# A change to a kernel

A Trainium2 kernel in raw Bass. Each change is traced through the code before it is run; then its result is given, and at the end why.

## The inputs

From the reference program:

~~~python
D_MODEL = 2048
BATCH = 1
SEQ = 256
DEPTH = 2
EXPAND = 2
W_MIX = EXPAND * D_MODEL
W_CONV = W_MIX // 2
CONV_GROUPS = 16
CONV_WIDTH = 3
N_RET_HEADS = 8
W_RET = W_MIX - W_CONV
RET_DV = W_RET // N_RET_HEADS
RET_DK = RET_DV // 2
W_QK = N_RET_HEADS * RET_DK
RET_CHUNK = 128
ROPE_THETA = 10000.0
NORM_EPS = 1e-6
W_IN_SPLITS = (W_CONV, W_CONV, W_CONV, W_CONV, W_QK, W_QK, W_RET, W_RET)
W_IN_TOTAL = sum(W_IN_SPLITS)
kernel_name = "hybrid_shortconv_retention_parallel_heads"
_drawn_inputs = setup_inputs
def setup_inputs(seed: int = 0) -> dict:
    key = jax.random.key(seed)
    ks = jax.random.split(key, 12)
    f32 = jnp.float32
    x = jax.random.normal(ks[0], (BATCH, SEQ, D_MODEL), f32)
    c = jax.random.normal(ks[1], (BATCH, D_MODEL), f32)
    offset = jax.random.randint(ks[2], (BATCH, 1), 0, 1024, dtype=jnp.int32)
    positions = jnp.arange(SEQ, dtype=jnp.int32)[None, :] + offset
    norm_pre = 1.0 + 0.05 * jax.random.normal(ks[3], (DEPTH, D_MODEL), f32)
    norm_post = 1.0 + 0.05 * jax.random.normal(ks[4], (DEPTH, D_MODEL), f32)
    w_ada = 0.1 * D_MODEL ** -0.5 * jax.random.normal(ks[5], (DEPTH, D_MODEL, 3 * D_MODEL), f32)
    b_ada = 0.01 * jax.random.normal(ks[6], (DEPTH, 3 * D_MODEL), f32)
    w_in = D_MODEL ** -0.5 * jax.random.normal(ks[7], (DEPTH, D_MODEL, W_IN_TOTAL), f32)
    conv_w = CONV_WIDTH ** -0.5 * jax.random.normal(ks[8], (DEPTH, CONV_WIDTH, W_CONV), f32)
    gn_gain = 1.0 + 0.05 * jax.random.normal(ks[9], (DEPTH, W_RET), f32)
    w_out = W_MIX ** -0.5 * jax.random.normal(ks[10], (DEPTH, W_MIX, D_MODEL), f32)
    return {"x": x, "c": c, "positions": positions, "norm_pre": norm_pre, "norm_post": norm_post,
            "w_ada": w_ada, "b_ada": b_ada, "w_in": w_in, "conv_w": conv_w,
            "gn_gain": gn_gain, "w_out": w_out}
def setup_inputs(seed=0):
    import zlib
    import numpy as np
    out = dict(_drawn_inputs(seed))
    spreads = {}
    factors = {'norm_pre': 6.423, 'norm_post': 8.0, 'b_ada': 3.971, 'gn_gain': 200.0}
    for name, (base, spread) in spreads.items():
        noise = np.random.default_rng([zlib.crc32(name.encode()), seed]).standard_normal(out[name].shape)
        drawn = base * np.exp(spread * noise) if base else spread * noise
        out[name] = __import__('jax').numpy.asarray(drawn.astype(out[name].dtype))
    for name, factor in factors.items():
        out[name] = (out[name] * factor).astype(out[name].dtype)
    return out
~~~

## The kernel

This version passes the check below. Parts that the changes do not touch are left out, as marked.

~~~python
# ... lines 1 to 6 stand in the diff
F32 = mybir.dt.float32
F32R = mybir.dt.float32r
I32 = mybir.dt.int32
ALU = mybir.AluOpType
ACT = mybir.ActivationFunctionType
P = 128
D = 2048
S = 256
LAYERS = 2
KT = D // P
NT = S // P
W_CONV = 2048
HEADS = 8
DK, DV = 128, 256
HALF = DK // 2
W_QK = HEADS * DK
CONV_K = 3
EPS = 1e-6
COL_GB, COL_GC, COL_U, COL_G = 0, W_CONV, 2 * W_CONV, 3 * W_CONV
COL_Q = 4 * W_CONV
COL_V = COL_Q + 2 * W_QK
COL_GR = COL_V + HEADS * DV
BLK = 512
TILES = BLK // P
CK = 4
GROUPS = KT // CK
TURNS = 4
NB = D // BLK
OUT_CH = 2 * D // (CK * P)
SLOTS = 4
RING = 4
COL = 32
QK, VV, GR, GC, UU, GG, GB = range(7)
BLOCKS = 7
BLOCK_COL = {VV: COL_V, GR: COL_GR, GC: COL_GC, UU: COL_U, GG: COL_G, GB: COL_GB}
OUT_ORDER = (0, 1, 2, 4, 5, 6, 7, 3)
# ... lines 43 to 45 left out
def chunk_table():
# ... lines 47 to 51 left out
    for l in range(LAYERS):
# ... lines 53 to 57 left out
        for nb in range(NB):
            for w in range(OUT_CH):
                table.append(Chunk(True, l, nb, 0, w, q, w == 0, w == OUT_CH - 1))
            q += 1
    return table
CH = chunk_table()
# ... lines 64 to 69 stand in the diff
USUAL = Steps_at(rope=5, radd=6, trq=6, qkt=8, v=9, scores=7, p=9, inner=9, stats=11, sgr=13, yn=13, mult=14,
                 tr=14, yrhi=16, yrlo=17, gcopy=17, cu=21, trc=21, y0=23, conv=24, sg=25, gate=29, trg=29,
                 ymul=31, yhi=32, ylo=33)
FIRST = Steps_at(rope=2, radd=3, trq=4, qkt=6, v=3, scores=6, p=8, inner=9, stats=11, sgr=7, yn=13, mult=13,
# ... lines 74 to 90 left out
    for part in (1, 0):
# ... lines 92 to 105 left out
LOADS = load_table()
# ... lines 107 to 109 left out
    for i, (kind, n, _) in enumerate(LOADS):
# ... lines 111 to 114 left out
def build(nc, x, c, positions, norm_pre, norm_post, w_ada, b_ada, w_in, conv_w, gn_gain, w_out,
          consts, decay, out):
    ctx = ExitStack()
    with ctx:
        top = [-(-nc.sbuf_base // 64) * 64]
        def place(name, shape, dt=F32, at=None):
            offset = top[0] if at is None else at
            t = nc.alloc_sbuf_tensor_at(name, shape, dt, offset=offset)
            if at is None:
                size = 4
                for n in shape[1:]:
                    size *= n
                top[0] += -(-size // 32) * 32
            return t, offset
        def sb(name, shape, dt=F32):
            return place(name, shape, dt)[0]
        def sem(name):
# ... lines 132 to 138 stand in the diff
        w_lo = sb("w_lo", [P, RING, 2, BLK], F32R)
        R1, R2, R3 = (sb(f"R{i}", [P, 4, S]) for i in (1, 2, 3))
        R4, at_r4 = place("R4", [P, 4, S])
        v_sb = sb("v_sb", [P, NT, BLK])
# ... lines 143 to 146 left out
        diag = sb("diag", [P, NT, P])
        ident = sb("ident", [P, P + HALF])
        ones = sb("ones", [P, P])
        prm = sb("prm", [P, PRM])
        mod = sb("mod", [P, LAYERS, 2 * KT])
        ga = sb("ga", [P, LAYERS, KT])
        c_silu = sb("c_silu", [P, KT])
        stats = sb("stats", [P, 4, 6])
        mv = sb("mv", [P, 4, 2])
        rs4 = sb("rs4", [P, 4])
# ... lines 157 to 171 stand in the diff
        def tok(t):
            return wide(t).rearrange("p (i n) -> p i n", i=NT)
        def psum(name):
            return ctx.enter_context(nc.psum_tensor(name, [P, NT, BLK], F32))
        Z = [psum("Z0"), psum("Z1")]
        A, B = psum("A"), psum("B")
        def four(t):
            return t[:, :, :].rearrange("p a (q s) -> p (a q) s", q=2)
# ... lines 180 to 185 left out
        s_hi = sem("w_hi_done")
        s_lo = sem("w_lo_done")
        s_pe = sem("half_chunks_multiplied")
# ... lines 189 to 198 left out
        s_ga = sem("scale_gain_done")
        s_gsum = sem("gate_summed")
        s_gp = sem("gate_gain_done")
        s_xsq = sem("x_squared")
        s_var = sem("variance_done")
        s_pow = sem("rstd_done")
        s_diag = sem("rstd_on_diagonals")
        s_xt = sem("x_transposed")
        s_tmp = sem("h_full")
        s_hhi = sem("h_hi_done")
        s_h = sem("h_split")
# ... lines 210 to 212 left out
        s_part = sem("partial_copied")
        s_fin = sem("partial_added")
# ... lines 215 to 228 left out
        s_yrlo = sem("yret_split")
# ... lines 230 to 238 left out
        s_ylo = sem("yconv_split")
        s_o0 = sem("out_first_tile")
        s_sq = sem("o_squared")
        s_og = sem("o_gated")
        s_xn = sem("x_new")
# ... lines 244 to 250 left out
            def then(self, ins):
                ins.then_inc(self.s, 1)
                self.n += 1
            def wait(self):
                self.eng.wait_ge(self.s, self.n)
        def slot_of(n):
            return PLACE["w", n, 0] % SLOTS
        def turn_of(n):
            return [t for t in range(ALL_TURNS) if 0 <= n - base(t) < 40]
        def z_free(q):
            return s_z[q % 2], q // 2 - FRONT // 2 + 1
# ... lines 262 to 265 left out
        def xt_bank(l, g):
            return A if l and g % 2 else B
# ... lines 268 to 283 left out
        def p_buf(t):
            at = part[:, VV, :, :].rearrange("p a s -> p (a s)") if t < 2 else wide(R4)
            return at[:, 0:2 * 3 * P].rearrange("p (h s) -> p h s", h=2)
        def cu_bank(t):
# ... lines 288 to 293 stand in the diff
        def _(sp):
            def rows_of(w, kc):
                return w[kc * CK * P:(kc + 1) * CK * P, :].rearrange("(a p) n -> p a n", p=P)
            for i in range(NT):
                sp.dma_start(xt[:, i, :], x[0, i * P:(i + 1) * P, :]).then_inc(s_x, 16)
            for i, (kind, n, kc) in enumerate(LOADS):
                slot = i % SLOTS
                if i >= SLOTS:
                    was, m, k = LOADS[i - SLOTS]
                    if was == "w":
                        sp.wait_ge(s_lo, 2 * m + 2)
                    elif was == "front":
                        sp.wait_ge(s_front, GROUPS * m + k + 1)
                    else:
                        before = sum(a in ("ada", "gate") for a, _, _ in LOADS[:i - SLOTS])
                        sp.wait_ge(s_adac, before + 1)
                dst = stage[:, slot, :, :]
# ... lines 311 to 322 left out
                else:
# ... lines 324 to 338 left out
                    else:
                        col = BLOCK_COL[ch.b] + ch.j * BLK
# ... lines 341 to 344 left out
                    for t in turn_of(n):
                        if n - base(t) == steps(t).p + 6 and t < ALL_TURNS - 1:
                            sp.wait_ge(s_p, t + 1)
                            sp.dma_start(dec[:, :, :], decay[(t + 1) % TURNS, :, :, :]).then_inc(s_dec, 16)
            for i in range(NT):
                for piece in range(2):
                    sp.wait_ge(s_xn, 4 + 2 * i + piece + 1)
                    cols = slice(piece * D // 2, (piece + 1) * D // 2)
                    sp.dma_start(out[0, i * P:(i + 1) * P, cols], xt[:, i, cols]).then_inc(s_out, 16)
            sp.wait_ge(s_out, 16 * 2 * NT)
        @block.scalar
# ... lines 356 to 396 stand in the diff
                act.dma_start(R1[48 * l:48 * l + 48, 0, 0:P], b_ada[l, :].rearrange("(r q) -> r q", q=P))\
                    .then_inc(s_par, 16)
                act.dma_start(R1[16 * l:16 * l + 16, 1, 0:P], norm_pre[l, :].rearrange("(r q) -> r q", q=P))\
# ... lines 400 to 412 left out
            for i in range(NT):
                N.activation(part[:, 2 * i:2 * i + 2, :, :].rearrange("p a b c -> p (a b c)"), xt[:, i, :], ACT.Square,
                             accum_out=xsq[:, i, 0:1]).then_inc(s_xsq, 1)
            h_full(0, 0)
            for n, ch in enumerate(CH):
                cast(n, 0)
                if 2 <= n < BLOCKS + 2:
                    act.wait_ge(s_pe, 2 * (n - 1))
                    N.copy(part[:, n - 2, :, :], Z[n % 2][:, :, :]).then_inc(s_part, 1)
                if n == AT_IN[0, 0, 0, 2]:
# ... lines 423 to 436 stand in the diff
                for t in turn_of(n):
                    at, s = steps(t), n - base(t)
# ... lines 439 to 445 stand in the diff
                    if s == at.v and t > 0:
                        act.wait_ge(s_pe, z_done(t, VV))
                        act.wait_ge(s_in, t)
                        N.copy(v_sb[:, :, :], z_of(t, VV)).then_inc(taken(t, VV)[0], 1)
                    if s == at.sgr:
                        if t == 0:
                            act.wait_ge(s_fin, 3 * BLOCKS - BLOCKS + GR + 1)
                        else:
                            act.wait_ge(s_pe, z_done(t, GR))
                            act.wait_ge(s_rope, t + 1)
                        N.activation(sgr_buf(t), z_of(t, GR), ACT.Silu).then_inc(taken(t, GR)[0], 1)
                    if s == at.yn:
                        act.wait_ge(s_rs, t + 1)
                        act.wait_ge(s_trq, t + 1)
                        for q in range(4):
                            h, i = divmod(q, 2)
                            ins = N.activation(yn_buf(t)[:, i, h * DV:(h + 1) * DV], B[:, h, i * DV:(i + 1) * DV],
# ... lines 463 to 475 left out
                    if s == at.y0:
# ... lines 477 to 480 left out
                        for e in range(TILES):
                            w = PRM_CW + 48 * (t // TURNS) + KT * (CONV_K - 1) + 4 * (t % TURNS) + e
                            ins = N.activation(R4[:, e, :], cu_bank(t)[:, e, :], ACT.Copy, scale=prm[:, w:w + 1])
                        ins.then_inc(s_y0, 1)
                    if s == at.sg:
                        if t == 0:
                            act.wait_ge(s_fin, 3 * BLOCKS - BLOCKS + GG + 1)
                        else:
                            act.wait_ge(s_pe, z_done(t, GG))
                            act.wait_ge(*taken(t, UU))
                        N.activation(sg_buf(t), z_of(t, GG), ACT.Silu).then_inc(taken(t, GG)[0], 1)
                    if s == at.yhi:
                        act.wait_ge(s_ym, t + 1)
                        N.copy(YC[:, 4 * (t % TURNS):4 * (t % TURNS) + 4, 0:S], R4[:, :, :]).then_inc(s_yhi, 1)
            squares(1, NB - 1)
        @block.vector
        def _(dve):
# ... lines 498 to 507 stand in the diff
                if kc == 0:
                    m, g = count // GROUPS, 0
# ... lines 510 to 514 left out
                for a in range(CK):
                    k = CK * kc + a
                    w = stage[:, i % SLOTS, a, :]
                    if k == 0:
                        ins = V.tensor_scalar(acc[:, :], w, c_silu[:, k:k + 1], None, ALU.mult)
                    else:
                        ins = V.scalar_tensor_tensor(acc[:, :], w, c_silu[:, k:k + 1], acc[:, :],
# ... lines 522 to 525 left out
                    else:
                        ins.then_inc(s_adac, 1)
            def mods(k, l, part_, g, bank):
                dve.wait_ge(s_sum, k + 1)
                cols = slice(part_ * KT + 4 * g, part_ * KT + 4 * g + 4)
# ... lines 531 to 533 left out
            def gains(l, g, count):
                dve.wait_ge(s_mod, count)
# ... lines 536 to 565 stand in the diff
                cols = slice(nb * BLK, (nb + 1) * BLK)
                me.then(V.tensor_tensor(wide(R1)[:, 0:BLK], B[:, 0, :], rows[:, 0, cols], ALU.add))
# ... lines 568 to 582 stand in the diff
                    dve.wait_ge(s_sum, k)
                V.tensor_copy(acc[:, :], A[:, k % 2, :]).then_inc(s_row, 1)
# ... lines 585 to 588 left out
            V.memset(ones[:, :], 1.0).then_inc(s_ones, 1)
            V.memset(c_cols[:, :, :], 0.0).then_inc(s_ones, 1)
            for i, (col, n) in enumerate(((PRM_PRE, 80), (PRM_B, 96), (PRM_CW, 96))):
                dve.wait_ge(s_tp, i + 1)
# ... lines 593 to 601 stand in the diff
            front_mods(1)
            h_split(0, 0, 0)
            ada_seen = 0
            for n, ch in enumerate(CH):
# ... lines 606 to 608 left out
                if n - 2 >= BLOCKS and n - 2 < FRONT:
                    was = CH[n - 2]
                    dve.wait_ge(s_pe, 2 * (n - 1))
                    if was.g == 1:
                        dve.wait_ge(s_part, was.b + 1)
                    else:
# ... lines 615 to 628 stand in the diff
                        front_row(k)
                    if ch.b == 4:
                        front_mods(k)
                    if ch.b == 5:
                        front_row(k + 1)
                    if ch.b == 6:
# ... lines 635 to 641 stand in the diff
                    if at_n - GROUPS <= n < at_n:
                        ada_chunk(("ada", m, n - at_n + GROUPS), n - at_n + GROUPS, ada_seen)
# ... lines 644 to 648 left out
                            gains(1, g, 2 * GROUPS + m + 1)
                if ch.out and GATE_FROM <= ch.g < GATE_FROM + GROUPS:
# ... lines 651 to 657 stand in the diff
                    at, s = steps(t), n - base(t)
                    if s == at.rope:
                        every = [tab[:, :, :].rearrange("p i (o f) -> p i o f", o=1).broadcast_to([P, NT, 8, HALF])
                                 for tab in (cos_t, sin_t)]
                        z = z_of(t, QK).rearrange("p i (o f) -> p i o f", f=HALF)
                        r1, r2 = (tok(r).rearrange("p i (o f) -> p i o f", f=HALF) for r in (R1, R2))
# ... lines 664 to 670 stand in the diff
                        V.tensor_tensor(r1, z, every[0], ALU.mult)
                        V.tensor_tensor(r2, z, every[1], ALU.mult).then_inc(taken(t, QK)[0], 1)
                    if s == at.radd:
                        r1, r2 = (wide(r).rearrange("p (o e f) -> p o e f", e=2, f=HALF) for r in (R1, R2))
                        dve.wait_ge(*taken(t, QK))
                        V.tensor_tensor(r1[:, :, 0, :], r1[:, :, 0, :], r2[:, :, 1, :], ALU.subtract)
                        V.tensor_tensor(r1[:, :, 1, :], r1[:, :, 1, :], r2[:, :, 0, :], ALU.add).then_inc(s_rope, 1)
                    if s == at.p:
# ... lines 679 to 682 left out
                        for h in range(2):
                            V.tensor_tensor(p_buf(t)[:, h, 0:S], A[:, h, 0:S], dec[:, h, :], ALU.mult)
                            ins = V.tensor_tensor(p_buf(t)[:, h, S:S + P], A[:, h, S:S + P], dec[:, h, 0:P], ALU.mult)
# ... lines 686 to 727 left out
                    if s == at.gate:
                        if t == 0:
                            dve.wait_ge(s_fin, 3 * BLOCKS - BLOCKS + GB + 1)
                        else:
                            dve.wait_ge(s_pe, z_done(t, GB))
                            dve.wait_ge(s_trc, t + 1)
                        dve.wait_ge(*taken(t, GG))
                        V.tensor_tensor(gate_buf(t), z_of(t, GB), sg_buf(t), ALU.mult).then_inc(taken(t, GB)[0], 1)
                    if s == at.ymul:
                        dve.wait_ge(s_trg, t + 1)
                        dve.wait_ge(s_cv, t + 1)
                        V.tensor_tensor(R4[:, :, :], gate_bank(t), R4[:, :, :], ALU.mult).then_inc(s_ym, 1)
                    if s == at.ylo:
                        dve.wait_ge(s_yhi, t + 1)
# ... lines 742 to 748 stand in the diff
            me = Chain(pool, s_pd)
# ... lines 750 to 760 stand in the diff
            step(G.tensor_copy(pos_f[:, :], pos_i[:, :]))
            for i in range(NT):
                step(G.tensor_scalar(ang[:, i * HALF:(i + 1) * HALF], ident[:, P:P + HALF], pos_f[:, i:i + 1], None,
# ... lines 764 to 785 left out
            for t in range(ALL_TURNS):
# ... lines 787 to 790 left out
                me.wait()
                me.then(G.tensor_tensor(rs4[:, :], rs4[:, :], mhalf[:, :], ALU.pow))
                me.then(G.tensor_scalar(nb4[:, :], mv[:, :, 0], -1.0, None, ALU.mult))
# ... lines 794 to 837 stand in the diff
                if kc == 0 and k >= 2:
                    pe.wait_ge(s_mod, k - 1)
                for a in range(CK):
                    ins = T.matmul(A[COL * a:COL * (a + 1), k % 2, :], c_cols[:, CK * kc + a, :],
                                   stage[:, i % SLOTS, a, :], start=kc == 0, stop=kc == GROUPS - 1)
                ins.then_inc(s_front, 1)
            def over_partitions(bank):
                for t in range(TILES):
# ... lines 846 to 856 stand in the diff
                for e in range(4):
                    for i in range(NT):
                        ins = T.transpose(dst[:, e, i * P:(i + 1) * P], src[:, i, e * P:(e + 1) * P], I)
                return ins
            pe.wait_ge(s_par, 16 * 10)
            for i, n in enumerate((80, 96, 96)):
                src = (1, 0, 2)[i]
                T.transpose((Z[0], Z[0], Z[1])[i][:, i % 2, 0:n], R1[0:n, src, 0:P], ident[0:n, 0:n]).then_inc(s_tp, 1)
            pe.wait_ge(s_cs, 2)
            for k in range(2):
                for kc in range(GROUPS):
                    front_chunk(k, kc)
# ... lines 869 to 902 stand in the diff
                        pe.wait_ge(s_mod, 2 * GROUPS + m)
                        t, s = max((t, n - base(t)) for t in turn_of(n))
# ... lines 905 to 908 left out
                        else:
                            pe.wait_ge(s_yrlo, t + 1)
                        over_partitions(A[:, 0, :])
                if ch.out and ch.g == GATE_SUM:
                    m = NB * ch.l + ch.j
                    pe.wait_ge(s_adac, GROUPS * (2 * GROUPS + m + 1))
                    pe.wait_ge(s_cv, TURNS * (ch.l + 1))
                    if m:
                        pe.wait_ge(s_gp, m)
                    T.matmul(B[:, 0, :], ones[:, :], acc[:, :], start=True, stop=True).then_inc(s_gsum, 1)
                for t in turn_of(n):
                    at, s = steps(t), n - base(t)
# ... lines 921 to 932 stand in the diff
                        if t:
                            pe.wait_ge(s_ym if t > 1 else s_cv, t)
                        pe.wait_ge(s_mod, 2 * GROUPS + sum(m_at + 2 <= n for m_at in ADA_SUM))
                        for h in range(2):
                            q, k = R3[:, h, :], R3[:, 2 + h, :]
                            T.matmul(A[:, h, 0:S], k[:, 0:P], q, start=True, stop=True)
                            ins = T.matmul(A[:, h, S:S + P], k[:, P:S], q[:, P:S], start=True, stop=True)
                        ins.then_inc(s_sc, 1)
# ... lines 941 to 1001 left out
~~~

## The check

Each version is built for the chip and then run in the instruction-level simulator with its race detector on. The run must end, and the outputs must be finite and agree with the reference within bounds. A version can fail by a data race, a semaphore race, a deadlock, NaN or inf, wrong values, a read of memory that it has not written, or a refusal by the build. The simulator fills memory that was never written with NaN and refuses most reads of bytes that still belong to an earlier tile.

## Change 1, to the kernel above

~~~diff
--- before.py
+++ after.py
@@ -1,6 +1,7 @@
 import math
 from collections import namedtuple
 from contextlib import ExitStack
+from itertools import chain
 import numpy as np
 import concourse.bass as bass
 from concourse import mybir
@@ -64,6 +65,17 @@
 AT_IN = {(c.l, c.j, c.b, c.g): n for n, c in enumerate(CH) if not c.out}
 AT_OUT = {(c.l, c.j, c.g): n for n, c in enumerate(CH) if c.out}
 FRONT = GROUPS * BLOCKS
+NEXT = AT_IN[1, 0, 0, 0]
+BY_TILES = [(AT_OUT[l, NB - 1, OUT_CH - 2], AT_OUT[l, NB - 1, OUT_CH - 1]) for l in range(LAYERS)] + [(NEXT, NEXT + 1)]
+IN_RING = [(n, h) for n in range(len(CH)) if n != NEXT for h in range(2)]
+RING_NO = {nh: u for u, nh in enumerate(IN_RING)}
+UNITS = [(0, g, half, None) for g in range(GROUPS) for half in range(2)]
+UNITS += [(1, g, None, i) for i in range(NT) for g in range(2)]
+UNITS += [(1, g, half, None) for g in range(2, GROUPS) for half in range(2)]
+UNIT = {u: k for k, u in enumerate(UNITS)}
+COLUMNS = [(0, g, None) for g in range(GROUPS)] + [(1, g, i) for i in range(NT) for g in range(2)]
+COLUMNS += [(1, g, None) for g in range(2, GROUPS)]
+COLUMN = {u: k for k, u in enumerate(COLUMNS)}
 FRONT_AFTER = [2, 2, 2, 2, 1, 1, 1] + [2, 1, 1, 1, 1, 1, 1] + [2, 1, 1, 1, 0, 0, 0] + [0] * BLOCKS
 Steps_at = namedtuple("Steps_at", "rope radd trq qkt v scores p inner stats sgr yn mult tr yrhi yrlo"
                       " gcopy cu trc y0 conv sg gate trg ymul yhi ylo")
@@ -132,7 +144,7 @@
             return ctx.enter_context(nc.semaphore(name))
         H, at_h = place("H", [P, KT, 2 * S], F32R)
         YC, at_yc = place("YC", [P, KT, 2 * S], F32R)
-        YR = sb("YR", [P, KT, 2 * S], F32R)
+        YR, at_yr = place("YR", [P, KT, 2 * S], F32R)
         xt = sb("xt", [P, NT, D])
         stage = sb("stage", [P, SLOTS, CK, BLK])
         w_hi = sb("w_hi", [P, RING, 2, BLK], F32R)
@@ -157,15 +169,17 @@
         nb4 = sb("nb4", [P, 4])
         ssq = sb("ssq", [P, NT, NB])
         xsq = sb("xsq", [P, NT, 2])
-        var2 = sb("var2", [P, NT])
-        rs2 = sb("rs2", [P, NT])
+        var2 = sb("var2", [P, 2 * NT])
+        rs2 = sb("rs2", [P, 2 * NT])
         mhalf = sb("mhalf", [P, 4])
         pos_i = sb("pos_i", [P, NT], I32)
         pos_f = sb("pos_f", [P, NT])
         assert top[0] <= nc.sbuf_usable_end, top
-        og, _ = place("og", [P, NT, D], F32, at_h)
-        rows, _ = place("rows", [P, 2, D], F32, at_h + 4 * NT * D)
+        rows, _ = place("rows", [P, 2, D], F32, at_h)
+        og, _ = place("og", [P, NT, D], F32, at_h + 4 * 2 * D)
         part, _ = place("part", [P, BLOCKS, NT, BLK], F32, at_yc)
+        next_hi, _ = place("next_hi", [P, 2, 2, BLK], F32R, at_yr)
+        next_lo, _ = place("next_lo", [P, 2, 2, BLK], F32R, at_yr + 4 * 4 * BLK)
         c_cols, _ = place("c_cols", [P, KT, COL], F32, at_r4)
         def wide(t):
             return t[:, :, :].rearrange("p a s -> p (a s)")
@@ -288,6 +302,24 @@
             return four(A if t == 0 else B)
         def gate_bank(t):
             return four(B if t == 0 else A)
+        def w_bufs(n, h):
+            if n == NEXT:
+                return next_hi[:, h, :, :], next_lo[:, h, :, :]
+            u = RING_NO[n, h] % RING
+            return w_hi[:, u, :, :], w_lo[:, u, :, :]
+        def w_free(n, h):
+            if n == NEXT:
+                return 2 * (AT_OUT[0, NB - 1, OUT_ORDER.index(GROUPS + 1)] + 1)
+            if RING_NO[n, h] < RING:
+                return 0
+            m, k = IN_RING[RING_NO[n, h] - RING]
+            return 2 * m + k + 1
+        def unit_tiles(half):
+            return range(4) if half is None else range(2 * half, 2 * half + 2)
+        def tokens(i):
+            return slice(0, S) if i is None else slice(i * P, (i + 1) * P)
+        def group_units(l, g):
+            return max(k for k, u in enumerate(UNITS) if u[0:2] == (l, g)) + 1
         def tmp_buf(g):
             return (R1, R3)[g % 2]
         @block.sync
@@ -356,41 +388,47 @@
         def _(act):
             N = nc.scalar
             def cast(n, h):
-                u = 2 * n + h
                 if h == 0:
                     act.wait_ge(s_stage[slot_of(n)], STAGED[PLACE["w", n, 0]])
-                if u >= RING:
-                    act.wait_ge(s_pe, u - RING + 1)
-                N.copy(w_hi[:, u % RING, :, :], stage[:, slot_of(n), 2 * h:2 * h + 2, :]).then_inc(s_hi, 1)
+                if w_free(n, h):
+                    act.wait_ge(s_pe, w_free(n, h))
+                N.copy(w_bufs(n, h)[0], stage[:, slot_of(n), 2 * h:2 * h + 2, :]).then_inc(s_hi, 1)
+            def h_unit(l, g, half, i):
+                act.wait_ge(s_ga, GROUPS * l + g + 1)
+                act.wait_ge(s_xt, COLUMN[l, g, i] + 1)
+                if GROUPS * l + g >= 2:
+                    before = GROUPS * l + g - 2
+                    act.wait_ge(s_h, group_units(before // GROUPS, before % GROUPS))
+                for t in unit_tiles(half):
+                    k = 4 * g + t
+                    src = xt_bank(l, g)[:, :, t * P:(t + 1) * P]
+                    dst = tmp_buf(g)[:, t, :].rearrange("p (i n) -> p i n", i=NT)
+                    if i is not None:
+                        src, dst = src[:, i, :], dst[:, i, :]
+                    ins = N.activation(dst, src, ACT.Identity, bias=mod[:, l, k:k + 1], scale=ga[:, l, k:k + 1])
+                ins.then_inc(s_tmp, 1)
             def h_full(l, g):
                 for half in range(2):
-                    if half == 0:
-                        act.wait_ge(s_ga, GROUPS * l + g + 1)
-                        act.wait_ge(s_xt, GROUPS * l + g + 1)
-                        if GROUPS * l + g >= 2:
-                            act.wait_ge(s_h, 2 * (GROUPS * l + g - 1))
-                    for t in range(2 * half, 2 * half + 2):
-                        k = 4 * g + t
-                        N.activation(tmp_buf(g)[:, t, :], four(xt_bank(l, g))[:, t, :], ACT.Identity,
-                                     bias=mod[:, l, k:k + 1], scale=ga[:, l, k:k + 1]).then_inc(s_tmp, 1)
+                    h_unit(l, g, half, None)
+            def square(l, nb, i):
+                if i == 0:
+                    act.wait_ge(s_o0, NB * l + nb + 1)
+                else:
+                    act.wait_ge(s_pe, 2 * (AT_OUT[l, nb, OUT_CH - 1] + 1))
+                if l + nb:
+                    act.wait_ge(s_sq, 2 * (NB * l + nb - 1) + i + 1)
+                zz = Z[CH[AT_OUT[l, nb, 0]].q % 2]
+                N.activation(tok(R3)[:, i, :], zz[:, i, :], ACT.Square,
+                             accum_out=ssq[:, i, nb:nb + 1]).then_inc(s_sq, 1)
             def squares(l, nb):
                 for i in range(NT):
-                    if i == 0:
-                        act.wait_ge(s_o0, NB * l + nb + 1)
-                    else:
-                        act.wait_ge(s_pe, 2 * (AT_OUT[l, nb, OUT_CH - 1] + 1))
-                        if l + nb:
-                            act.wait_ge(s_sq, 2 * (NB * l + nb))
-                    zz = Z[CH[AT_OUT[l, nb, 0]].q % 2]
-                    N.activation(tok(R3)[:, i, :], zz[:, i, :], ACT.Square,
-                                 accum_out=ssq[:, i, nb:nb + 1]).then_inc(s_sq, 1)
-            def x_squares(l):
-                for i in range(NT):
-                    for piece in range(2):
-                        act.wait_ge(s_xn, 4 * l + 2 * i + piece + 1)
-                        junk = ((R2, R3), (R4, v_sb))[i][piece]
-                        N.activation(wide(junk), xt[:, i, piece * D // 2:(piece + 1) * D // 2], ACT.Square,
-                                     accum_out=xsq[:, i, piece:piece + 1]).then_inc(s_xsq, 1)
+                    square(l, nb, i)
+            def x_squares(i):
+                for piece in range(2):
+                    act.wait_ge(s_xn, 2 * i + piece + 1)
+                    junk = wide((R2, R4)[piece]) if i == 0 else part[:, piece, :, :].rearrange("p a s -> p (a s)")
+                    N.activation(junk, xt[:, i, piece * D // 2:(piece + 1) * D // 2], ACT.Square,
+                                 accum_out=xsq[:, i, piece:piece + 1]).then_inc(s_xsq, 1)
             act.dma_start(ident[:, :], consts).then_inc(s_par, 16)
             act.dma_start(R1[64:80, 1, 0:P], c[0, :].rearrange("(r q) -> r q", q=P)).then_inc(s_par, 16)
             for l in range(LAYERS):
@@ -423,14 +461,21 @@
                     act.wait_ge(s_ang, 1)
                     N.activation(sin_t[:, :, :], wide(R2)[:, 0:NT * HALF], ACT.Sin).then_inc(s_sin, 1)
                     N.activation(cos_t[:, :, :], wide(R2)[:, 0:NT * HALF], ACT.Sin, scale=0.5).then_inc(s_sin, 1)
-                if n == AT_IN[1, 0, 0, 1]:
-                    squares(0, NB - 1)
+                if n == NEXT + 1:
                     x_squares(0)
-                    h_full(1, 0)
+                    square(0, NB - 1, 1)
                 cast(n, 1)
+                if n == NEXT:
+                    square(0, NB - 1, 0)
+                if n == NEXT + 1:
+                    for g in range(2):
+                        h_unit(1, g, None, 0)
+                    x_squares(1)
+                    for g in range(2):
+                        h_unit(1, g, None, 1)
                 if n < FRONT and ch.b == BLOCKS - 1 and ch.g < GROUPS - 1:
                     h_full(0, ch.g + 1)
-                if ch.l == 1 and not ch.out and ch.j == 0 and ch.b == QK and ch.g > 0:
+                if ch.l == 1 and not ch.out and ch.j == 0 and ch.b == QK and ch.g > 1:
                     h_full(1, ch.g)
                 if ch.out and ch.g == 1 and ch.j > 0:
                     squares(ch.l, ch.j - 1)
@@ -439,7 +484,7 @@
                     if s == at.qkt:
                         act.wait_ge(s_trq, t + 1)
                         if t == 0:
-                            act.wait_ge(s_h, 2 * GROUPS)
+                            act.wait_ge(s_h, group_units(0, GROUPS - 1))
                         else:
                             act.wait_ge(*taken(t - 1, GB))
                         N.copy(R3[:, :, :], four(B)).then_inc(s_qkt, 1)
@@ -498,10 +543,10 @@
             V = nc.vector
             me = Chain(dve, s_vd)
             def low(n, h):
-                u = 2 * n + h
-                dve.wait_ge(s_hi, u + 1)
-                V.tensor_tensor(w_lo[:, u % RING, :, :], stage[:, slot_of(n), 2 * h:2 * h + 2, :],
-                                w_hi[:, u % RING, :, :].bitcast(F32), ALU.subtract).then_inc(s_lo, 1)
+                hi, lo = w_bufs(n, h)
+                dve.wait_ge(s_hi, 2 * n + h + 1)
+                V.tensor_tensor(lo, stage[:, slot_of(n), 2 * h:2 * h + 2, :], hi.bitcast(F32), ALU.subtract)\
+                    .then_inc(s_lo, 1)
             def ada_chunk(what, kc, count):
                 i = PLACE[what]
                 dve.wait_ge(s_stage[i % SLOTS], STAGED[i])
@@ -536,30 +581,30 @@
                 V.scalar_tensor_tensor(ga[:, l, 4 * g:4 * g + 4], mod[:, l, KT + 4 * g:KT + 4 * g + 4], 1.0,
                                        prm[:, PRM_PRE + KT * l + 4 * g:PRM_PRE + KT * l + 4 * g + 4],
                                        ALU.add, ALU.mult).then_inc(s_ga, 1)
-            def h_split(l, g, half):
-                k = 4 * g + 2 * half
-                tmp = tmp_buf(g)[:, 2 * half:2 * half + 2, :]
-                dve.wait_ge(s_tmp, 4 * (GROUPS * l + g) + 2 * half + 2)
-                V.tensor_copy(H[:, k:k + 2, 0:S], tmp).then_inc(s_hhi, 1)
-                dve.wait_ge(s_hhi, 2 * (GROUPS * l + g) + half + 1)
-                V.tensor_tensor(H[:, k:k + 2, S:2 * S], tmp, H[:, k:k + 2, 0:S].bitcast(F32), ALU.subtract)\
-                    .then_inc(s_h, 1)
-            def variance(src, k):
-                me.then(V.tensor_reduce(var2[:, :], src, mybir.AxisListType.X, ALU.add))
+            def h_split(l, g, half, i=None):
+                k, lo = unit_tiles(half), tokens(i)
+                tmp = tmp_buf(g)[:, k.start:k.stop, lo]
+                k, hi = slice(4 * g + k.start, 4 * g + k.stop), slice(S + lo.start, S + lo.stop)
+                unit = UNIT[l, g, half, i]
+                dve.wait_ge(s_tmp, unit + 1)
+                V.tensor_copy(H[:, k, lo], tmp).then_inc(s_hhi, 1)
+                dve.wait_ge(s_hhi, unit + 1)
+                V.tensor_tensor(H[:, k, hi], tmp, H[:, k, lo].bitcast(F32), ALU.subtract).then_inc(s_h, 1)
+            def variance(src, col):
+                var = var2[:, col:col + 1]
+                me.then(V.tensor_reduce(var, src, mybir.AxisListType.X, ALU.add))
                 me.wait()
-                V.tensor_scalar(var2[:, :], var2[:, :], 1.0 / D, EPS, ALU.mult, ALU.add).then_inc(s_var, 1)
-                dve.wait_ge(s_pow, k)
-            def diagonals():
-                for i in range(NT):
-                    ins = V.tensor_scalar(diag[:, i, :], ident[:, 0:P], rs2[:, i:i + 1], None, ALU.mult)
-                ins.then_inc(s_diag, 1)
-            def gated(l, nb):
+                V.tensor_scalar(var, var, 1.0 / D, EPS, ALU.mult, ALU.add).then_inc(s_var, 1)
+            def diagonal(i):
+                V.tensor_scalar(diag[:, i, :], ident[:, 0:P], rs2[:, NT + i:NT + i + 1], None, ALU.mult)\
+                    .then_inc(s_diag, 1)
+            def gated(l, nb, i):
                 zz = Z[CH[AT_OUT[l, nb, 0]].q % 2]
-                dve.wait_ge(s_gp, NB * l + nb + 1)
-                for i in range(NT):
-                    dve.wait_ge(s_sq, 2 * (NB * l + nb) + i + 1)
-                    V.tensor_tensor(og[:, i, nb * BLK:(nb + 1) * BLK], zz[:, i, :], wide(R1)[:, 0:BLK], ALU.mult)\
-                        .then_inc(s_og if i == 0 else z_free(CH[AT_OUT[l, nb, 0]].q)[0], 1)
+                if i == 0:
+                    dve.wait_ge(s_gp, NB * l + nb + 1)
+                dve.wait_ge(s_sq, 2 * (NB * l + nb) + i + 1)
+                V.tensor_tensor(og[:, i, nb * BLK:(nb + 1) * BLK], zz[:, i, :], wide(R1)[:, 0:BLK], ALU.mult)\
+                    .then_inc(s_og if i == 0 else z_free(CH[AT_OUT[l, nb, 0]].q)[0], 1)
             def gate_row(l, nb):
                 dve.wait_ge(s_rows, 32 * (l + 1))
                 dve.wait_ge(s_gsum, NB * l + nb + 1)
@@ -568,15 +613,22 @@
                 me.wait()
                 V.tensor_tensor(wide(R1)[:, 0:BLK], wide(R1)[:, 0:BLK], rows[:, 1, cols], ALU.mult)\
                     .then_inc(s_gp, 1)
-            def layer_end(l):
-                gated(l, NB - 1)
-                dve.wait_ge(*z_free(CH[AT_OUT[l, NB - 1, 0]].q))
-                variance(ssq[:, :, :], 2 * l + 2)
-                for i in range(NT):
-                    for piece in range(2):
-                        cols = slice(piece * D // 2, (piece + 1) * D // 2)
-                        V.scalar_tensor_tensor(xt[:, i, cols], og[:, i, cols], rs2[:, i:i + 1], xt[:, i, cols],
-                                               ALU.mult, ALU.add).then_inc(s_xn, 1)
+            def o_end(l, i):
+                gated(l, NB - 1, i)
+                variance(ssq[:, i, :], i)
+            def x_new(l, i, piece):
+                if piece == 0:
+                    dve.wait_ge(s_pow, 2 + 2 * i if l == 0 else 6 + i)
+                    if i == 0:
+                        dve.wait_ge(s_og, NB * (l + 1))
+                    else:
+                        dve.wait_ge(*z_free(CH[AT_OUT[l, NB - 1, 0]].q))
+                cols = slice(piece * D // 2, (piece + 1) * D // 2)
+                V.scalar_tensor_tensor(xt[:, i, cols], og[:, i, cols], rs2[:, i:i + 1], xt[:, i, cols],
+                                       ALU.mult, ALU.add).then_inc(s_xn, 1)
+            def x_end(i):
+                dve.wait_ge(s_xsq, 2 + 2 * i + 2)
+                variance(xsq[:, i, :], NT + i)
             def front_row(k):
                 dve.wait_ge(s_front, GROUPS * (k + 1))
                 if k:
@@ -593,9 +645,10 @@
                 V.tensor_copy(prm[:, col:col + n], (Z[0], Z[0], Z[1])[i][:, i % 2, 0:n]).then_inc(s_prm, 1)
             dve.wait_ge(s_prm, 3)
             dve.wait_ge(s_xsq, 2)
-            V.tensor_scalar(var2[:, :], xsq[:, :, 0], 1.0 / D, EPS, ALU.mult, ALU.add).then_inc(s_var, 1)
+            V.tensor_scalar(var2[:, NT:2 * NT], xsq[:, :, 0], 1.0 / D, EPS, ALU.mult, ALU.add).then_inc(s_var, 1)
             dve.wait_ge(s_pow, 1)
-            diagonals()
+            for i in range(NT):
+                diagonal(i)
             front_row(0)
             front_mods(0)
             front_row(1)
@@ -615,14 +668,26 @@
                         dve.wait_ge(s_fin, n - 2 - 2 * BLOCKS + 1)
                     dst = v_sb[:, :, :] if (was.g, was.b) == (GROUPS - 1, VV) else part[:, was.b, :, :]
                     V.tensor_tensor(dst, Z[n % 2][:, :, :], part[:, was.b, :, :], ALU.add).then_inc(s_fin, 1)
-                if n == AT_IN[1, 0, 0, 1]:
-                    layer_end(0)
-                    dve.wait_ge(s_xsq, 2 + 4)
-                    variance(xsq[:, :, :], 3)
-                    diagonals()
-                    for half in range(2):
-                        h_split(1, 0, half)
+                if n == NEXT + 1:
+                    x_end(0)
+                    gated(0, NB - 1, 1)
+                    dve.wait_ge(s_pow, 3)
+                    diagonal(0)
+                    variance(ssq[:, 1, :], 1)
                 low(n, 1)
+                if n == NEXT:
+                    o_end(0, 0)
+                    for piece in range(2):
+                        x_new(0, 0, piece)
+                if n == NEXT + 1:
+                    for g in range(2):
+                        h_split(1, g, None, 0)
+                        x_new(0, 1, g)
+                    x_end(1)
+                    dve.wait_ge(s_pow, 5)
+                    diagonal(1)
+                    for g in range(2):
+                        h_split(1, g, None, 1)
                 if n < FRONT and ch.g < GROUPS - 1:
                     k = 2 * (ch.g + 1)
                     if ch.b == 3:
@@ -635,7 +700,7 @@
                         front_mods(k + 1)
                         for half in range(2):
                             h_split(0, ch.g + 1, half)
-                if ch.l == 1 and not ch.out and ch.j == 0 and ch.b == QK and ch.g > 0:
+                if ch.l == 1 and not ch.out and ch.j == 0 and ch.b == QK and ch.g > 1:
                     for half in range(2):
                         h_split(1, ch.g, half)
                 for m, at_n in enumerate(ADA_SUM):
@@ -651,7 +716,8 @@
                     ada_chunk(("gate", NB * ch.l + ch.j, ch.g - GATE_FROM), ch.g - GATE_FROM, ada_seen)
                     ada_seen += 1
                 if ch.out and ch.g == 1 and ch.j > 0:
-                    gated(ch.l, ch.j - 1)
+                    for i in range(NT):
+                        gated(ch.l, ch.j - 1, i)
                 if ch.out and ch.g == GATE_AT:
                     gate_row(ch.l, ch.j)
                 for t in turn_of(n):
@@ -664,7 +730,7 @@
                         if t == 0:
                             dve.wait_ge(s_tab, 1)
                             dve.wait_ge(s_fin, 3 * BLOCKS - BLOCKS + QK + 1)
-                            dve.wait_ge(s_h, 2 * GROUPS)
+                            dve.wait_ge(s_h, group_units(0, GROUPS - 1))
                         else:
                             dve.wait_ge(s_pe, z_done(t, QK))
                             dve.wait_ge(s_trg if t > 1 else s_trq, t)
@@ -742,7 +808,10 @@
                         k = slice(4 * (t % TURNS), 4 * (t % TURNS) + 4)
                         V.tensor_tensor(YC[:, k, S:2 * S], R4[:, :, :], YC[:, k, 0:S].bitcast(F32), ALU.subtract)\
                             .then_inc(s_ylo, 1)
-            layer_end(1)
+            for i in range(NT):
+                o_end(1, i)
+                for piece in range(2):
+                    x_new(1, i, piece)
         @block.gpsimd
         def _(pool):
             G = nc.gpsimd
@@ -750,11 +819,11 @@
             def step(ins):
                 me.then(ins)
                 me.wait()
-            def rstd(k):
+            def rstd(k, cols):
                 pool.wait_ge(s_var, k)
-                G.tensor_tensor(rs2[:, :], var2[:, :], mhalf[:, 0:NT], ALU.pow).then_inc(s_pow, 1)
+                G.tensor_tensor(rs2[:, cols], var2[:, cols], mhalf[:, cols], ALU.pow).then_inc(s_pow, 1)
             step(G.memset(mhalf[:, :], -0.5))
-            rstd(1)
+            rstd(1, slice(NT, 2 * NT))
             ang, u, m = (wide(R2)[:, i * NT * HALF:(i + 1) * NT * HALF] for i in range(3))
             pool.wait_ge(s_pos, 16 * NT)
             pool.wait_ge(s_par, 16 * 10)
@@ -794,44 +863,62 @@
                 me.wait()
                 G.tensor_tensor(nb4[:, :], nb4[:, :], rs4[:, :], ALU.mult).then_inc(s_rs, 1)
                 if t == TURNS - 1:
-                    rstd(2)
-                    rstd(3)
-            rstd(4)
+                    for i in range(NT):
+                        rstd(2 + 2 * i, slice(i, i + 1))
+                        rstd(3 + 2 * i, slice(NT + i, NT + i + 1))
+            for i in range(NT):
+                rstd(6 + i, slice(i, i + 1))
         @block.tensor
         def _(pe):
             T = nc.tensor
             I = ident[:, 0:P]
-            def half_chunk(n, h):
+            def z_wait(n):
+                ch = CH[n]
+                if not ch.first or ch.q < 2:
+                    return
+                if ch.q - 2 < BLOCKS:
+                    pe.wait_ge(s_part, ch.q - 1)
+                elif ch.q - 2 < FRONT:
+                    pe.wait_ge(s_fin, ch.q - 1 - BLOCKS)
+                else:
+                    pe.wait_ge(*z_free(ch.q - 2))
+            def products(n, h, i):
                 ch = CH[n]
                 z = Z[ch.q % 2]
-                if ch.first and h == 0 and ch.q >= 2:
-                    if n < FRONT:
-                        if ch.q - 2 < BLOCKS:
-                            pe.wait_ge(s_part, ch.q - 1)
-                        else:
-                            pe.wait_ge(s_fin, ch.q - 1 - BLOCKS)
-                    elif ch.q - 2 < FRONT:
-                        pe.wait_ge(s_fin, ch.q - 1 - BLOCKS)
+                for a in (2 * h, 2 * h + 1):
+                    if ch.out:
+                        k = CK * OUT_ORDER[ch.g] + a
+                        y, k = (YC, k) if k < KT else (YR, k - KT)
                     else:
-                        pe.wait_ge(*z_free(ch.q - 2))
-                pe.wait_ge(s_lo, 2 * n + h + 1)
+                        y, k = H, CK * ch.g + a
+                    hh, hl = y[:, k, i * P:(i + 1) * P], y[:, k, S + i * P:S + (i + 1) * P]
+                    hi, lo = w_bufs(n, h)
+                    wh, wl = hi[:, a % 2, :], lo[:, a % 2, :]
+                    stop = ch.last and a == CK - 1
+                    T.matmul(z[:, i, :], hh, wh, start=ch.first and a == 0, stop=False)
+                    T.matmul(z[:, i, :], hh, wl, start=False, stop=False)
+                    ins = T.matmul(z[:, i, :], hl, wh, start=False, stop=stop)
+                if i == 0 and ch.out and ch.last and h == 1:
+                    ins.then_inc(s_o0, 1)
+                if i == NT - 1:
+                    ins.then_inc(s_pe, 1)
+            def by_tiles(pair):
+                z_wait(pair[0])
                 for i in range(NT):
-                    for a in (2 * h, 2 * h + 1):
-                        if ch.out:
-                            k = CK * OUT_ORDER[ch.g] + a
-                            y, k = (YC, k) if k < KT else (YR, k - KT)
-                        else:
-                            y, k = H, CK * ch.g + a
-                        hh, hl = y[:, k, i * P:(i + 1) * P], y[:, k, S + i * P:S + (i + 1) * P]
-                        u = (2 * n + h) % RING
-                        wh, wl = w_hi[:, u, a % 2, :], w_lo[:, u, a % 2, :]
-                        stop = ch.last and a == CK - 1
-                        T.matmul(z[:, i, :], hh, wh, start=ch.first and a == 0, stop=False)
-                        T.matmul(z[:, i, :], hh, wl, start=False, stop=False)
-                        ins = T.matmul(z[:, i, :], hl, wh, start=False, stop=stop)
-                    if i == 0 and ch.out and ch.last and h == 1:
-                        ins.then_inc(s_o0, 1)
-                ins.then_inc(s_pe, 1)
+                    for n in pair:
+                        if n == NEXT + 1 and i == 0:
+                            pe.wait_ge(s_diag, 2 + 2)
+                            for g in range(2):
+                                x_columns(1, g, 1)
+                        if n == NEXT + 1 and i == 1:
+                            pe.wait_ge(s_tmp, group_units(1, 0))
+                            x_columns(1, 2)
+                        for h in range(2):
+                            if n >= NEXT and not CH[n].out:
+                                pe.wait_ge(s_h, UNIT[1, n - NEXT, None, i] + 1)
+                            if i == 0:
+                                pe.wait_ge(s_lo, 2 * n + h + 1)
+                            products(n, h, i)
             def front_chunk(k, kc):
                 i = PLACE["front", k, kc]
                 pe.wait_ge(s_stage[i % SLOTS], STAGED[i])
@@ -846,11 +933,11 @@
                     ins = T.matmul(bank[:, 2 * t:2 * t + 2], acc[:, t * P:(t + 1) * P], ones[:, 0:2],
                                    start=True, stop=True)
                 ins.then_inc(s_sum, 1)
-            def x_columns(l, g):
-                for t in range(4):
-                    for i in range(NT):
+            def x_columns(l, g, tile=None):
+                for i in range(NT) if tile is None else (tile,):
+                    for t in range(4):
                         k = 4 * g + t
-                        ins = T.matmul(four(xt_bank(l, g))[:, t, i * P:(i + 1) * P], xt[:, i, k * P:(k + 1) * P],
+                        ins = T.matmul(xt_bank(l, g)[:, i, t * P:(t + 1) * P], xt[:, i, k * P:(k + 1) * P],
                                        diag[:, i, :], start=True, stop=True)
                 ins.then_inc(s_xt, 1)
             def turned(dst, src):
@@ -869,34 +956,41 @@
                 pe.wait_ge(s_row, k + 1)
                 over_partitions(A[:, k % 2, :])
                 if k == 0:
-                    pe.wait_ge(s_diag, 1)
+                    pe.wait_ge(s_diag, 2)
                     x_columns(0, 0)
             for n, ch in enumerate(CH):
-                if n == AT_IN[1, 0, 0, 0]:
-                    pe.wait_ge(s_diag, 2)
-                    x_columns(1, 0)
-                    x_columns(1, 1)
-                for h in range(2):
-                    if not ch.out and ch.b == QK and (ch.j == 0):
-                        pe.wait_ge(s_h, 2 * (GROUPS * ch.l + ch.g) + h + 1)
-                    if ch.out and ch.j == 0 and h == 0:
-                        g = OUT_ORDER[ch.g]
-                        pe.wait_ge(s_ylo if g < GROUPS else s_yrlo, TURNS * ch.l + g % GROUPS + 1)
-                    half_chunk(n, h)
+                if n == NEXT:
+                    pe.wait_ge(s_diag, 2 + 1)
+                    for g in range(2):
+                        x_columns(1, g, 0)
+                for pair in BY_TILES:
+                    if n == pair[1]:
+                        by_tiles(pair)
+                if n not in chain(*BY_TILES):
+                    z_wait(n)
+                    for h in range(2):
+                        if not ch.out and ch.b == QK and ch.j == 0:
+                            pe.wait_ge(s_h, UNIT[ch.l, ch.g, h, None] + 1)
+                        if ch.out and ch.j == 0 and h == 0:
+                            g = OUT_ORDER[ch.g]
+                            pe.wait_ge(s_ylo if g < GROUPS else s_yrlo, TURNS * ch.l + g % GROUPS + 1)
+                        pe.wait_ge(s_lo, 2 * n + h + 1)
+                        for i in range(NT):
+                            products(n, h, i)
                 if n < FRONT and ch.g < GROUPS - 1:
                     for i in range(FRONT_AFTER[n]):
                         g, at = front_at(n, i)
                         front_chunk(2 * g + at // GROUPS, at % GROUPS)
                     if ch.b == 1:
-                        pe.wait_ge(s_tmp, 4 * (ch.g + 1))
+                        pe.wait_ge(s_tmp, group_units(0, ch.g))
                         x_columns(0, ch.g + 1)
                     if ch.b in (3, 5):
                         k = 2 * (ch.g + 1) + (ch.b == 5)
                         pe.wait_ge(s_row, k + 1)
                         over_partitions(A[:, k % 2, :])
-                if ch.l == 1 and not ch.out and ch.j == 0 and ch.b == QK and ch.g < 2:
-                    pe.wait_ge(s_tmp, 4 * (GROUPS + ch.g + 1))
-                    x_columns(1, ch.g + 2)
+                if n == NEXT + 1:
+                    pe.wait_ge(s_tmp, group_units(1, 1))
+                    x_columns(1, 3)
                 for m, at_n in enumerate(ADA_SUM):
                     if n == at_n:
                         pe.wait_ge(s_adac, GROUPS * (m + 1))
@@ -921,12 +1015,12 @@
                     if s == at.trq:
                         pe.wait_ge(s_rope, t + 1)
                         if t == 0:
-                            pe.wait_ge(s_tmp, 4 * GROUPS)
+                            pe.wait_ge(s_tmp, group_units(0, GROUPS - 1))
                         else:
                             pe.wait_ge(s_cv, t)
                             pe.wait_ge(s_yn, t)
                         if t == TURNS:
-                            pe.wait_ge(s_tmp, 4 * 2 * GROUPS)
+                            pe.wait_ge(s_tmp, group_units(1, GROUPS - 1))
                         turned(four(B), tok(R1)).then_inc(s_trq, 1)
                     if s == at.scores:
                         pe.wait_ge(s_qkt, t + 1)
~~~

### Trace

1. Hunks in order.
- Header: `chain` import, `NEXT`, `BY_TILES`, `IN_RING`/`RING_NO`, `UNITS`/`UNIT`, `COLUMNS`/`COLUMN`.
- Placement: `var2`, `rs2` widen to 4; `rows` and `og` swap halves of `H`; `next_hi`/`next_lo` lie in `YR`.
- Helpers: `w_bufs`, `w_free`, `unit_tiles`, `tokens`, `group_units`.
- ACT: `cast`, `h_unit`, `square`, `x_squares`; the layer boundary is cut by token tile; junk goes to R2, R4 and `part`.
- DVE: `low`, `h_split`, `variance`, `diagonal`, `gated`, `o_end`, `x_new`, `x_end`.
- Pool: `rstd(k, cols)` in a new sequence.
- PE: `z_wait`, `products`, `by_tiles`, `x_columns` per tile; `s_diag`, `s_tmp`, `s_xt`, `s_h` thresholds recounted.

2. Bytes. `H` holds 16·512·4 = 32768 bytes per partition, 2048 per k. `rows` takes 0..16383 (k 0..7), `og` takes 16384..32767 (k 8..15). Does layer 1's early split damage live data? `h_split(1,0/1,None,0)` writes k 0..7, that is, `rows`. The last layer-0 `gate_row` ends in `s_gp`, which `gated(0,3,0)` waits for earlier on the same queue. Groups 2 and 3 overwrite `og` only at NEXT+2 and later, behind `s_tmp`; that chain goes back through `s_diag` 4, `s_pow` 5, `s_xsq` 6 and `s_xn` 4, so both tile-1 `x_new` reads are over. The `rows` DMA wait is left out; under the printed ascending `ch.g` use, k 0..7 are retired no later than the old k 8..15.

3. `next_hi` is 2·2·512·4 = 8192 bytes at `at_yr`, `next_lo` 8192 more: YR k 0..7, out groups 4 and 5. `OUT_ORDER.index(5)` is 4, so `w_free(NEXT, h)` is `2 * (AT_OUT[0, 3, 4] + 1)`. Group 4 is at position 3, group 5 at 4: both read out. Remaining positions 5, 6, 7 read groups 6, 7 and YC group 3. The first layer-1 YR write follows PE transposes issued after NEXT's products, and the Trainium skill's TensorE page says matmuls complete in program order. Closed.

4. Ring. For n < NEXT, `RING_NO` = 2n+h, same slots as before. (NEXT+1, 0) has number 2·NEXT, predecessor (NEXT-2, 0), threshold 2(NEXT-2)+1. (NEXT+2, 0) has predecessor (NEXT-1, 0). (NEXT+3, 0) has (NEXT+1, 0). In `by_tiles` each `s_pe` increment comes with tile 1 in the order pair[0] h0, h1, pair[1] h0, h1, so the thresholds keep their meaning. The pair holds 4 halves and RING is 4: all four casts can finish before any pair product, as they need only chunks n-2.

5. Counts. UNITS: layer 0 gives 0..7; (1,0,tile 0)=8, (1,1,tile 0)=9, (1,0,tile 1)=10, (1,1,tile 1)=11, then 12..15. ACT issues exactly that order, one `s_tmp` each; DVE increments `s_hhi` and `s_h` in that order. COLUMNS: 0..3, then (0,t0)=4, (1,t0)=5, (0,t1)=6, (1,t1)=7, (1,2)=8, (1,3)=9; PE issues that order. `group_units(0,3)` = 8, `(1,0)` = 11, `(1,1)` = 12, `(1,3)` = 16.

6. Statistics. DVE `s_var` order: 1 initial (cols 2,3), 2 `ssq` tile 0 (col 0), 3 `x_end(0)` (col 2), 4 `ssq` tile 1 (col 1), 5 `x_end(1)` (col 3), 6 and 7 at the end. Pool: `rstd(2)` col 0, `rstd(3)` col 2, `rstd(4)` col 1, `rstd(5)` col 3, then 6, 7 on cols 0, 1. `x_new` waits for 2, 4, 6, 7; diagonals for 3, 5. `mhalf` has 4 columns. `s_diag`: 2 initial, then 3 and 4. `s_xsq`: 2, 4, 6. Every pair agrees.

7. Is there a cycle at the boundary? PE does the last out pair; tile 0 gives `s_o0` 4. ACT at NEXT casts both halves, then `square(0,3,0)`. DVE lowers both, then `o_end(0,0)` and two `x_new`. ACT at NEXT+1: cast h0, `x_squares(0)` (`s_xn` 1, 2), `square` tile 1 (`s_pe` 2·NEXT, already owed by PE), cast h1. DVE: `x_end(0)`, `gated` tile 1, `diagonal(0)`, variance, `low`. PE waiting for `s_diag` 3 has nothing outstanding that these need. Then columns of tile 0, ACT units 8 and 9, DVE splits and `s_xn` 3, 4, ACT `x_squares(1)`, DVE `diagonal(1)`, PE's `s_diag` 4, tile-1 columns, units 10 and 11, products. No back edge.

8. Is ACT's R3 write raced? `square(0,3,1)` writes R3 groups 2,3 and `h_unit(1,1,None,0)` writes across all four groups. The unit waits for `s_xt` 6, behind `s_diag` 3, issued after `gated(0,3,1)` waited for `s_sq` 8. The same chain covers R1, where the gate row lives until `gated(0,3,1)` has read it, since DVE is strict FIFO and the increment rides the later diagonal. Closed.

9. PSUM. `xt_bank(l,g)[:, i, ...]` now keeps one token tile per bank. PE writing tile 1 of A or B leaves ACT's tile-0 bank alone. `x_columns(1,2)` rewrites both B banks after `s_tmp` 11 (unit 10 done); `x_columns(1,3)` rewrites A after 12. Z tiles are separate banks, so `gated` on tile 0 does not meet PE on tile 1. ACT and DVE use one Z tile in turn by `s_sq`. Each bank still starts with `start` on chunk NEXT a=0, and the pair's tile order does not interleave groups in one bank. `z_wait(NEXT)` covers q-2; the previous q has the other Z.

10. Layout. Source `[P, NT, P]` goes to `tmp_buf(g)[:, t, :]` viewed `(i n)`: the transposed token order is unchanged. `h_split` takes columns lo and S+lo, matching `hh` and `hl` in `products`.

11. Junk for `x_squares(1)`: `part` pieces 0 and 1, 8192 bytes, YC k 0..3. ACT has waited for `s_pe` 2·NEXT, so all YC readers are done. R2 and R4 writes follow `s_xn` 1 and 2, past DVE's `ylo`. The later R2/R4 writers come behind `s_xsq`. The exact aliases of `yn_buf` and `sgr_buf` are left out.

12. End of layer 1: `o_end(1,0)`, `x_new` on `s_og` 8 and `s_pow` 6, then tile 1 on `z_free` and 7. SP's `s_xn` 5..8 matches the piece order.

13. Weighing: counts, ring, aliases and wait order all close. The riskiest new access is the tile-0 unit into R1 and R3 while tile 1 of layer 0 is being finished; it is closed by `gated(0, NB - 1, 1)` standing before `diagonal(0)`. What remains is in unprinted lines, notably the `rows` load and ADA placement. The forecast is a pass.

Verdict before the run: it passes the check (chance of passing: 86 in 100).

### Result

The version passed the check. It also gave the right result on a Trainium2 chip.

## Why change 1 passed

A near version failed with a data race:

~~~text
RaceCondition: Single-core race (core 0)
WRITE(H_49) without proper synchronization with prior op READ(og_83) which is DVE instruction #721, but this WRITE is only synchronized with DVE instructions through #719.
[cut]
~~~

From that version to this one:

~~~diff
--- before.py
+++ after.py
@@ -176,6 +176,6 @@
         pos_f = sb("pos_f", [P, NT])
         assert top[0] <= nc.sbuf_usable_end, top
-        og, _ = place("og", [P, NT, D], F32, at_h)
-        rows, _ = place("rows", [P, 2, D], F32, at_h + 4 * NT * D)
+        rows, _ = place("rows", [P, 2, D], F32, at_h)
+        og, _ = place("og", [P, NT, D], F32, at_h + 4 * 2 * D)
         part, _ = place("part", [P, BLOCKS, NT, BLK], F32, at_yc)
         next_hi, _ = place("next_hi", [P, 2, 2, BLK], F32R, at_yr)
~~~

The tightest place is the tile-1 tail of layer 0, which DVE interleaves with layer 1's first splits: `h_split(1, g, None, 0)` then `x_new(0, 1, g)`. `H` spends 2048 bytes per k. With `rows` placed at `at_h` (k 0..7) and `og` at `at_h + 4 * 2 * D` (k 8..15), splits of groups 0 and 1 land only on `rows`. Its last layer-0 reader, `gate_row`, ends in `s_gp`, which `gated` waits for. Groups 2 and 3, which do cover `og`, are split after the chain `s_xn` 4, `s_xsq` 6, `s_pow` 5, `s_diag` 4.

In the near version `og` lay on k 0..7, so tile 1 of `og` was k 4..7. `h_split(1, 1, None, 0)` writes exactly k 4..7, between `x_new(0, 1, 0)` and `x_new(0, 1, 1)`. The message names a write of H against DVE's read of `og`, #721, covered only through #719. Likely pair: `x_new(0, 1, 0)` reading k 4..5, and the following `V.tensor_copy(H[:, k, lo], tmp)`. By the same arithmetic piece 1 would also read k 6..7 after they were partly overwritten (not run as a separate result). The rule, from the message, is that issue order on DVE alone does not order an overlapping write after a read.

The trace in hindsight. The forecast was right. Step 2 decided it: it put `rows` on k 0..7 and `og` on k 8..15 and followed `s_xn` 4 to the later groups. The recounts hold: `s_pow` 2, 4, 6, 7 for `x_new`, `s_tmp` 11 and 12, ring threshold 2(NEXT-2)+1, junk on YC k 0..3. Step 13 ranked the R1 and R3 units as riskiest; the near run shows that the `og` placement of step 2 was fragile too. Steps 2 (the `rows` load), 3 (YR writes), and 11 (R2 and R4 users) rested partly on left-out lines; the pass settles those doubts for the simulator, and the chip run gave the right result.

To carry over. When a layer boundary is cut by tile so that new writes interleave with the old layer's last reads, map each aliased buffer to the exact slices the early writes touch, and wherever they overlap require a completed semaphore chain from the last read or, where both are on one engine, a wait or an explicit drain between them.
